# A change to a kernel

A Trainium2 kernel in raw Bass. Each change is traced through the code before it is run; then its result is given, and at the end why.

## The inputs

From the reference program:

~~~python
D_MODEL = 1024
BATCH = 1
SEQ = 1024
DEPTH = 1
D_MIX = D_MODEL
D_A = D_MIX // 2
D_B = D_MIX - D_A
HEAD_DIM = 64
N_GROUPS_A = D_A // HEAD_DIM
N_GROUPS_B = D_B // HEAD_DIM
K_SHORT = 3
K_CONFORMER = 31
K_FFN = 3
D_FF = 2816
D_IN = 3 * D_A + 2 * D_B
RMS_EPS = 1e-6
LN_EPS = 1e-5
DEPTH_2 = 2
N_A = DEPTH_2 // 2
N_B = DEPTH_2 - N_A
EXPAND = 2
A_WIDTH = EXPAND * D_MODEL
POOL_WINDOWS = (2, 4, 8, 16)
N_POOL_GROUPS = len(POOL_WINDOWS)
GROUP_WIDTH = A_WIDTH // N_POOL_GROUPS
N_HEADS = D_MODEL // HEAD_DIM
N_KV_HEADS = max(1, N_HEADS // 8)
GQA_GROUPS = N_HEADS // N_KV_HEADS
B_WIDTH = N_HEADS * HEAD_DIM
WINDOW = 128
BLOCK = 128
N_BUCKETS = 32
MAX_DISTANCE = 128
EPS = 1e-6
NEG_INF = -1e30
_drawn_inputs = setup_inputs
def setup_inputs(seed=0):
    out = dict(first_inputs(seed))
    for name, value in second_inputs(seed + 1).items():
        if name != "x":
            out[name + "_2"] = value
    return out
def setup_inputs(seed=0):
    import zlib
    import numpy as np
    out = dict(_drawn_inputs(seed))
    spreads = {}
    factors = {'conv_b_b': 4.085,
     'ln_b_b': 7.492,
     'norm_g_2': 4.152,
     'ada_b_2': 3.799,
     'a_scale_2': 3.038,
     'kv_norm_g_2': 8.0,
     'kv_ada_b_2': 8.0,
     'b_sinks_2': 64.0,
     'rel_bias_2': 3.25}
    for name, (base, spread) in spreads.items():
        noise = np.random.default_rng([zlib.crc32(name.encode()), seed]).standard_normal(out[name].shape)
        drawn = base * np.exp(spread * noise) if base else spread * noise
        out[name] = __import__('jax').numpy.asarray(drawn.astype(out[name].dtype))
    for name, factor in factors.items():
        out[name] = (out[name] * factor).astype(out[name].dtype)
    return out
~~~

## The kernel

This version passes the check below. Parts that the changes do not touch are left out, as marked.

~~~python
import math
from contextlib import ExitStack
import concourse.bass as bass
from concourse import mybir
P = 128
D = 1024
S = 1024
HALF = S // 2
KT = D // P
DM = 512
MT = DM // P
DFF = 2816
FT = DFF // P
TAPS = 31
POOL_WINDOWS = (2, 4, 8, 16)
GROUPS = len(POOL_WINDOWS)
HEADS, HD = 16, 64
BLOCK = 128
NB = S // BLOCK
# ... lines 20 to 24 left out
for _name, _n in (("mix_g", KT), ("conv_a", 3 * MT), ("conv_b", TAPS * MT), ("conv_b_b", MT), ("ln_g", MT),
                  ("ln_b", MT), ("ffn_g", KT), ("conv_ffn", 3 * FT), ("fin1_g", KT), ("norm2_g", 2 * KT),
# ... lines 27 to 30 left out
NADA = 64
SHIFT0, SCALE0, GATE0, SHIFT1, SCALE1, GATE1, SHIFTKV, SCALEKV = 0, 8, 16, 24, 32, 40, 48, 56
HEAD_ORDER = [4 * q + o for q in range(HEADS // 4) for o in (0, 2, 1, 3)]
PAIR_PLACES = ([n % 3 for n in range(14)]
               + [2] + [0, 1, 2] * 10 + [0, 1]
               + [0, 1, 2, 0, 1, 2, 1] * GROUPS)
SLAB_PLACE = [2 * p + h for p in PAIR_PLACES for h in (0, 1)]
SLAB_PLACE += [0, 1] + [4]
SLAB_PLACE += [2 * p + h for p in (1, 0, 2, 0, 2, 0, 1, 2, 0, 1, 2, 0) for h in (0, 1)]
# ... lines 40 to 45 stand in the diff
POOL_TILE = FFN_TILE + 4 + 24 * FFN_LOOPS + 20
ATT_TILE = POOL_TILE + 56 * GROUPS
Q_TILE = ATT_TILE + 6
Z_TILE = Q_TILE + 16
def slab_ends():
    ends, t = [], 0
    def products(slabs, crossed=True):
        nonlocal t
        for n in range(slabs):
            ends.append(t + ((3 + n) if crossed else 2 * (n + 1)))
        t += 2 * slabs
    def down():
        nonlocal t
        t += 16
        ends.extend([t, t])
    for _ in range(4):
        products(2)
    products(12, False)
# ... lines 64 to 72 stand in the diff
        t += 4
        products(2, False)
        t += 16
        downs = [t, t]
        t += 4
        t += 16
        ends.extend(downs + [t, t])
    products(2), products(1, False), products(2)
    products(6, False)
    for n in (0, 0, 1, 0, 1, 0):
        down() if n else products(2, False)
# ... lines 84 to 86 left out
def refill_after(g, per=0, times=1):
    need = []
    for i in range(times):
        at = g + (per[0] * i if per else 0)
        older = [o for o in range(at) if SLAB_PLACE[o] == SLAB_PLACE[at]]
# ... lines 92 to 98 left out
def build(nc, x_in, vec_in, slab_in, ada_in, c_in, rel_in, sink_in, row_scratch, skew_scratch, out):
# ... lines 100 to 102 left out
    with root:
        def sb(scope, name, shape, dt=f32):
            return scope.enter_context(nc.sbuf_tensor(name, shape, dt))
        def sem(name):
            return root.enter_context(nc.semaphore(name))
        X = sb(root, "stream", [P, KT, S])
        HH = sb(root, "norm_hi", [P, KT, S], f32r)
        HL = sb(root, "norm_lo", [P, KT, S], f32r)
        WH = [sb(root, f"w_hi{n}", [P, 1024], f32r) for n in range(6)]
        WL = [sb(root, f"w_lo{n}", [P, 1024], f32r) for n in range(6)]
        RAW = [sb(root, f"w_raw{n}", [P, 1024]) for n in range(2)]
# ... lines 114 to 123 left out
        top = sb(root, "top", [P, 4, 4])
        neg_top = sb(root, "neg_top", [P, 4, 4])
        sink_gap = sb(root, "sink_gap", [P, 4, 4])
        sink_exp = sb(root, "sink_exp", [P, 4, 4])
        total = sb(root, "total", [P, 4, 4])
        with ExitStack() as s:
            MYH = [sb(s, f"mix_y_hi{n}", [P, 2, S], f32r) for n in range(2)]
            MYL = [sb(s, f"mix_y_lo{n}", [P, 2, S], f32r) for n in range(2)]
            UB = [sb(s, f"glu{n}", [P, 1056]) for n in range(5)]
# ... lines 133 to 140 stand in the diff
            SUM_PLAIN = sb(s, "sum_plain", [P, S])
        with ExitStack() as s:
            PH = sb(s, "pooled_hi", [P, 4, S], f32r)
            PL = sb(s, "pooled_lo", [P, 4, S], f32r)
            SZ = sb(s, "pool_gate", [P, 2, S])
            GYH = sb(s, "pool_y_hi", [P, 2, S], f32r)
            GYL = sb(s, "pool_y_lo", [P, 2, S], f32r)
            T = [sb(s, f"temp{n}", [P, 1044]) for n in range(3)]
        with ExitStack() as s:
            Q = sb(s, "q_then_o", [P, KT, S])
            KD = [sb(s, f"keys{n}", [P, S]) for n in range(2)]
            with ExitStack() as s2:
# ... lines 153 to 155 left out
            AYH = sb(s, "att_y_hi", [P, 2, S], f32r)
            AYL = sb(s, "att_y_lo", [P, 2, S], f32r)
            AZ = sb(s, "att_gate", [P, 2, S])
        V = [w[:, :].rearrange("p (b c) -> p b c", b=NB) for w in (WH[2], WL[2])]
        PT = [w[:, :].rearrange("p (k h q) -> p k (h q)", k=2, h=4) for w in (WH[3], WL[3])]
        VT = PB[0][:, :, :].rearrange("p a b -> p (a b)")
        psum = root.enter_context(nc.psum_tensor("psum", [P, 8, 512], f32))
        bank = [psum[:, n, :] for n in range(8)]
# ... lines 164 to 170 left out
        raw_ready = [sem(f"raw_ready{n}") for n in range(2)]
        w_hi_done, slab_ready = sem("w_hi_done"), sem("slab_ready")
        tiles = sem("tiles")
        act_read, dve_read = sem("act_read"), sem("dve_read")
# ... lines 175 to 187 left out
        f_conv, f_silu, f_mul, f_hi, f_lo = (sem(n) for n in ("f_conv", "f_silu", "f_mul", "f_hi", "f_lo"))
        c_loaded, c_ready, ada_loaded, ada_summed, ada_read = (
            sem(n) for n in ("c_loaded", "c_ready", "ada_loaded", "ada_summed", "ada_read"))
# ... lines 191 to 198 left out
        def hs(half):
            return slice(HALF * half, HALF * half + HALF)
        def body(t, half=None):
# ... lines 202 to 206 left out
        MIX, FFN, FIN1, POOL, KV, ATT, FIN2 = range(7)
        SUMS_BEFORE = {FFN: 0, FIN1: 1, KV: 2, FIN2: 3}
# ... lines 209 to 220 left out
        def sum_place(n, half):
            return SUM_PLAIN[:, hs(half)] if n == FIN1 else body(T[2], half)
        def piece(n, m):
            return body(T[1], m % 2) if n != ATT and m < 8 else slot(m)
        def gain(n, k):
# ... lines 226 to 233 left out
            at = KT * {POOL: 0, KV: 1, ATT: 2}[n] + k
            return gains[:, at:at + 1]
        def shift(n, k):
            if n not in (POOL, KV, ATT):
                return None
            at = {POOL: SHIFT0, KV: SHIFTKV, ATT: SHIFT1}[n] + k
            return mods[:, at:at + 1]
        block = root.enter_context(nc.Block())
        @block.sync
        def _(sp):
            sp.dma_start(vec[:, :], vec_in).then_inc(vec_ready, 16)
            for half in range(2):
                for k in range(0, KT, 2):
                    sp.dma_start(X[:, k:k + 2, hs(half)], x_in[:, k:k + 2, hs(half)]
                                 ).then_inc(x_ready[(8 * half + k) // 2], 16)
# ... lines 249 to 258 stand in the diff
            for half in range(2):
                for k in range(0, KT, 2):
                    sp.wait_ge(stream_normed, 16 + min(8 * half + k + 2, POOL_FROM))
                    if 8 * half + k + 2 > POOL_FROM:
                        sp.wait_ge(pool_normed, 8 * half + k + 2 - POOL_FROM)
                    sp.dma_start(out[:, k:k + 2, hs(half)], X[:, k:k + 2, hs(half)]).then_inc(out_done, 16)
            sp.wait_ge(out_done, 128)
        @block.gpsimd
        def _(gp):
            gp.wait_ge(setup_done, 1)
            def split(g, at, place, refill):
                if at >= 6:
                    gp.wait_ge(tiles, refill)
                gp.wait_ge(raw_ready[at % 2], 8 * (g - at % 2) + 16)
                nc.gpsimd.tensor_tensor(WH[place][:, :], RAW[at % 2][:, :], zero[:, :].to_broadcast([P, 1024]),
                                        ALU.add).then_inc(w_hi_done, 1)
                lower(g, at, place)
            def lower(g, at, place):
                gp.wait_ge(w_hi_done, g + 1)
                nc.gpsimd.tensor_tensor(WL[place][:, :], RAW[at % 2][:, :], WH[place][:, :].bitcast(f32),
                                        ALU.subtract).then_inc(slab_ready, 1)
            def lows(first, last):
                for g in range(first, last):
                    lower(g, g, SLAB_PLACE[g])
            def straight(first, last):
                for g in range(first, last):
                    split(g, g, SLAB_PLACE[g], refill_after(g))
# ... lines 286 to 300 left out
            for j in range(MT):
# ... lines 302 to 305 left out
                for half in range(2):
                    gp.wait_ge(act_read, 16 + 6 * j + 3 + half)
# ... lines 308 to 310 left out
                for half in range(2):
                    gp.wait_ge(my_hi, 2 * j + half + 1)
                    nc.gpsimd.tensor_tensor(MYL[j // 2][:, j % 2, hs(half)], body(T[0], half),
                                            MYH[j // 2][:, j % 2, hs(half)].bitcast(f32), ALU.subtract).then_inc(my_lo, 1)
# ... lines 315 to 357 left out
        def _(pe):
            def products(dst, terms):
                for n, (wh, wl, xh, xl) in enumerate(terms):
                    nc.tensor.matmul(dst, wh, xh, start=n == 0, stop=False)
                    nc.tensor.matmul(dst, wh, xl, start=False, stop=False)
                    last = nc.tensor.matmul(dst, wl, xh, start=False, stop=n == len(terms) - 1)
                return last
# ... lines 365 to 377 left out
            def slab_tile(t, place, half, at=None):
                terms = []
                for k in range(KT):
                    cols = slice(P * k, P * k + P)
                    terms.append((WH[place][:, cols], WL[place][:, cols], HH[:, k, hs(half)], HL[:, k, hs(half)]))
                products(bank[t % 4] if at is None else at, terms).then_inc(tiles, 1)
# ... lines 384 to 389 left out
            def gated_pair(t, g, norm, before=()):
                pe.wait_ge(slab_ready, g + 2)
                place = SLAB_PLACE[g]
                for half in range(2):
                    for reader, count in before:
                        pe.wait_ge(reader, count - 2 + 2 * half)
                    for k in range(KT):
# ... lines 397 to 400 left out
                        pe.wait_ge(lo_done, APPLIED_BEFORE[norm] + 8 * half + k + 1)
                        cols = slice(P * k, P * k + P)
                        xh, xl = HH[:, k, hs(half)], HL[:, k, hs(half)]
                        for n in range(2):
# ... lines 405 to 407 left out
                            last = nc.tensor.matmul(dst, wl, xh, start=False, stop=k == KT - 1)
                            if k == KT - 1:
                                last.then_inc(tiles, 1)
            def pair_job(t, g, place, own_base, before, crossed=True, part=range(4)):
                order = [(0, 0), (1, 0), (0, 1), (1, 1)] if crossed else [(0, 0), (0, 1), (1, 0), (1, 1)]
                for j in part:
                    n, half = order[j]
                    if j == 0:
                        pe.wait_ge(slab_ready, g + 1)
                    if n == 1 and order[j - 1][0] == 0 and j < 3:
                        pe.wait_ge(slab_ready, g + 2)
                    freed(j, act_read, own_base, before)
                    slab_tile(t + j, place + n, half)
            def down_job(t, g, place, own_base, before, yh, yl, norm=None, between=None):
                pe.wait_ge(slab_ready, g + 2)
                for j in range(16):
                    half, e = divmod(j, 8)
                    if between:
                        between(j)
                    if norm is not None and j == (13 if norm == POOL else 10):
                        stat(norm, 0)
                    freed(j, dve_read, own_base, before)
                    cols = slice(P * e, P * e + P)
                    products(bank[(t + j) % 4], [(WH[place + r][:, cols], WL[place + r][:, cols],
                                                  yh[:, r, hs(half)], yl[:, r, hs(half)]) for r in range(2)]
                             ).then_inc(tiles, 1)
# ... lines 434 to 436 left out
            for n in range(1, 4):
                pair_job(4 * n, 2 * n, SLAB_PLACE[2 * n], 4 * n, [(act_read, 4 * n)])
            for n in range(6):
                pair_job(16 + 4 * n, 8 + 2 * n, SLAB_PLACE[8 + 2 * n], 16 + 4 * n, [(act_read, 16 + 4 * n)],
                         crossed=False)
            def ln_sums(n, m):
                if (n, m) == (0, 4):
                    pe.wait_ge(conv_done, MT)
                    for half in range(2):
                        for j in range(MT):
                            last = nc.tensor.matmul(bank[4 + half], ones[:, :], body(UB[(j + 4) % 5], half),
                                                    start=j == 0, stop=j == MT - 1)
                        last.then_inc(ln_sum, 1)
                if (n, m) in ((0, 12), (1, 2)):
                    half = n
                    pe.wait_ge(ln_added, 3 * half + 3)
                    nc.tensor.matmul(bank[4 + half], ones[:, :], body(T[2], half), start=True, stop=True
                                     ).then_inc(ln_var, 1)
            def out_between(n, m):
                ln_sums(n, m)
                if m % 8 == 0:
                    pe.wait_ge(my_lo, 4 * n + (4 if n < 2 else 2 + 2 * (m // 8)))
            for n in range(4):
                down_job(OUT_TILE + 16 * n, 20 + 2 * n, SLAB_PLACE[20 + 2 * n], 16 * n,
# ... lines 461 to 470 stand in the diff
                    for j, (n, half) in enumerate(order):
# ... lines 472 to 494 stand in the diff
                    pe.wait_ge(slab_ready, g + n + 1)
                    for half in range(2):
                        pe.wait_ge(reader, count + half)
                        slab_tile(j + half, SLAB_PLACE[POOL_SLAB + n], half)
                if first_turn:
                    gated_pair(0, g, POOL, [(dve_read, d)])
                    pe.wait_ge(slab_ready, g + 3)
                    for half in range(2):
                        pe.wait_ge(act_read, a + 1 + 2 * half)
                        slab_tile(4 + half, SLAB_PLACE[POOL_SLAB + 2], half)
                    input_slab(3, 6, act_read, a + 3)
                else:
                    for n in range(4):
                        if n < 2:
                            input_slab(n, 2 * n, dve_read, d - 3 + 2 * n)
                        else:
                            input_slab(n, 2 * n, act_read, a + 2 * n - 3)
                for n in range(2):
                    input_slab(4 + n, 8 + 2 * n, act_read, a + 8 + 2 * n - 3)
                def group_product(j, first, before):
                    place = SLAB_PLACE[POOL_SLAB + 6 + first // 2]
                    for m, (e, half) in enumerate([(0, 0), (1, 0), (0, 1), (1, 1)]):
                        pe.wait_ge(before[0], before[1] - 3 + m)
                        terms = []
                        for k in range(4):
                            cols = slice(256 * k + P * e, 256 * k + P * e + P)
                            terms.append((WH[place][:, cols], WL[place][:, cols], PH[:, k, hs(half)], PL[:, k, hs(half)]))
                        products(bank[(j + m) % 4], terms).then_inc(tiles, 1)
                pe.wait_ge(slab_ready, g + 8)
# ... lines 524 to 527 left out
                def down(n, j, first):
                    pe.wait_ge(slab_ready, g + n + 2)
                    place = SLAB_PLACE[POOL_SLAB + n]
                    for m in range(16):
                        half, e = divmod(m, 8)
                        if e == 0:
                            pe.wait_ge(gy_lo, 8 * i + (0 if first else 4) + 2 * half + 2)
                        if last_turn and not first and m == 10:
                            stat(KV, 0)
                        if first and m < 4:
                            pe.wait_ge(act_read, a + 16 - 3 + m)
                        else:
                            pe.wait_ge(dve_read, d + (4 if first else 24) + m - 3)
                        cols = slice(P * e, P * e + P)
                        products(bank[(j + m) % 4], [(WH[place + r][:, cols], WL[place + r][:, cols],
                                                      GYH[:, r, hs(half)], GYL[:, r, hs(half)])
                                                     for r in range(2)]).then_inc(tiles, 1)
# ... lines 545 to 553 left out
            pe.wait_ge(slab_ready, g + 3)
            for half in range(2):
                pe.wait_ge(act_read, 192 + 4 + half - 3)
                slab_tile(t + 4 + half, SLAB_PLACE[g + 2], half)
            def query_pair(n, part=range(4)):
                g = ATT_SLAB + 3 + 2 * n
                pair_job(Q_TILE + 4 * n, g, SLAB_PLACE[g], 198 + 4 * n, [(act_read, 198 + 4 * n)],
                         crossed=False, part=part)
# ... lines 562 to 565 left out
            for b in range(NB):
                last = nc.tensor.transpose(bank[4 + b // 4][:, P * (b % 4):P * (b % 4) + P],
                                           VT[:, P * b:P * b + P], ident[:, :])
                if b % 4 == 3:
                    last.then_inc(v_turned, 1)
            query_pair(3, (0,))
            pe.wait_ge(v_split, 2)
            def first_gate(j):
                pe.wait_ge(slab_ready, ATT_SLAB + 11 + j // 2 + 1)
# ... lines 575 to 580 left out
            def scores(u):
# ... lines 582 to 586 left out
                for pos in range(4):
                    rows = slice(HD * (pos // 2), HD * (pos // 2) + HD)
                    dst = bank[4 + 2 * (u % 2) + pos // 2]
                    last = nc.tensor.matmul(dst[:, 256 * (pos % 2) + lo:256 * (pos % 2) + 256],
                                            Q[rows, q_tile + pos % 2, BLOCK * blk:BLOCK * blk + BLOCK],
                                            KD[group][rows, keys], start=True, stop=True)
                last.then_inc(scored, 1)
            def turn(u):
                pe.wait_ge(normed, u + 1)
                for chunk in range(first_chunk(u), 2):
                    if u:
                        pe.wait_ge(turned_split, chunks(u - 1, chunk + 1))
                    for pos in range(4):
                        last = nc.tensor.transpose(bank[chunk][:, P * pos:P * pos + P],
                                                   PB[u % 4][:, pos, BLOCK * chunk:BLOCK * chunk + BLOCK], ident[:, :])
                    last.then_inc(turned, 1)
            def mix_values(u):
                _, blk, _ = quad(u)
# ... lines 605 to 611 left out
                products(bank[2 + u % 2], terms).then_inc(mixed, 1)
            for u in range(32 + 4):
# ... lines 614 to 621 left out
                if 3 <= u < 35:
                    if u == 3:
                        pe.wait_ge(act_read, 214)
# ... lines 625 to 638 left out
            for j in range(32):
                half, n, e = j // 16, j // 8 % 2, j % 8
                if j in (0, 8):
                    pe.wait_ge(ay_lo, 6 + 2 * n)
                    pe.wait_ge(slab_ready, g + 2 * n + 2)
# ... lines 644 to 646 left out
                place, cols = SLAB_PLACE[g + 2 * n], slice(P * e, P * e + P)
                yh, yl = ((AYH, AYL), (HH, HL))[n]
                products(bank[(t + j) % 4], [(WH[place + r][:, cols], WL[place + r][:, cols],
                                              yh[:, r, hs(half)], yl[:, r, hs(half)]) for r in range(2)]
                         ).then_inc(tiles, 1)
            stat(FIN2, 1)
        @block.scalar
        def _(act):
            loads = [0]
            def weight_hi(g, at, place, refill):
                if refill is not None:
                    act.wait_ge(tiles, refill)
                act.wait_ge(raw_ready[at % 2], 8 * (g - at % 2) + 16)
                nc.scalar.copy(WH[place][:, :], RAW[at % 2][:, :]).then_inc(w_hi_done, 1)
# ... lines 661 to 663 left out
            def square(n, m):
# ... lines 665 to 672 left out
                at = 14 * SUMS_BEFORE[n] + 7 * half
                if k >= 2:
                    act.wait_ge(sum_done, at + k - 2 + (1 if k == 2 else 0))
                elif half == 1:
                    act.wait_ge(sum_done, at + k - 1)
# ... lines 678 to 697 left out
            def hi(n, m):
                half, k = divmod(m, 8)
                act.wait_ge(norm_done, APPLIED_BEFORE[n] + m + 1)
                if shift(n, k) is None:
                    nc.scalar.copy(HH[:, k, hs(half)], piece(n, m)).then_inc(hi_done, 1)
# ... lines 703 to 705 left out
            def norm_after_down(n, reads):
                for m in range(16):
                    act.wait_ge(dve_read, reads + m + 1)
# ... lines 709 to 719 left out
            def read_tile(t, dst, func=ACT.Copy, scale=1.0):
                count, b = t if isinstance(t, tuple) else (t, t % 4)
                act.wait_ge(tiles, count + 1)
                nc.scalar.activation(dst, bank[b], func, scale=scale).then_inc(act_read, 1)
# ... lines 724 to 753 left out
            for j in range(MT):
# ... lines 755 to 769 left out
                for half in range(2):
                    act.wait_ge(my_done, 2 * j + half + 1)
                    nc.scalar.copy(MYH[j // 2][:, j % 2, hs(half)], body(T[0], half)).then_inc(my_hi, 1)
# ... lines 773 to 784 left out
            for m, (half, j) in enumerate(LN_ORDER):
                if m % 4 == 0:
                    act.wait_ge(tiles, OUT_TILE + 16 * (1 + j // 2))
# ... lines 788 to 792 left out
                nc.scalar.copy(MYH[j // 2][:, j % 2, hs(half)], c).then_inc(my_hi, 1)
            norm_after_down(FFN, 48)
            weight_his(30, 34)
            act.wait_ge(tiles, FFN_TILE)
            act.dma_start(ADA[:, 0:ADA_FIRST, :], ada_in[0:ADA_FIRST, :, :].rearrange("s p n -> p s n")
                          ).then_inc(ada_loaded, 16)
            act.dma_start(c_act[:, :], c_in).then_inc(c_loaded, 16)
            def ffn_tile(f, t, b0, free_slot, place, y_free, refill=None):
                for n, (T_n, half) in enumerate(((0, 0), (1, 0), (0, 1), (1, 1))):
                    if free_slot:
                        act.wait_ge(f_conv if T_n == 0 else f_mul, f)
                    read_tile((t + n, (b0 + n) % 4), body(T[T_n], half))
                if refill:
                    refill()
                act.wait_ge(f_conv, f + 1)
                nc.scalar.activation(ACC, ACC, ACT.Silu).then_inc(f_silu, 1)
                act.wait_ge(tiles, y_free)
                act.wait_ge(f_mul, f + 1)
                nc.scalar.copy(FYH[:, place, :], ACC).then_inc(f_hi, 1)
            act.wait_ge(lo_done, APPLIED_BEFORE[FFN] + 16)
# ... lines 813 to 819 stand in the diff
                        weight_hi(n + 6 * i, n, SLAB_PLACE[n], end)
                refill(6, 2, t)
                ffn_tile(2 * i + 1, t, FFN_TILE + 4, True, 1, t, lambda: refill(8, 2, t + 4))
# ... lines 823 to 830 stand in the diff
            act.wait_ge(f_conv, FT)
            nc.scalar.activation(ACC, ACC, ACT.Silu).then_inc(f_silu, 1)
            for half in range(2):
# ... lines 834 to 840 stand in the diff
                square(FIN1, m)
                square_gained(m)
                if m == 2:
                    load_roots()
                if m == 11:
                    mean_root(POOL, 0)
            for m in range(16):
                hi(POOL, m)
                if m == 5:
                    mean_root(POOL, 1)
                if m in (7, 9):
                    weight_his(POOL_SLAB + m - 5, POOL_SLAB + m - 3)
            for half in range(2):
                mean_root(FIN1, half)
            act.wait_ge(lo_done, APPLIED_BEFORE[POOL] + 16)
            def pool_turn(g, first_turn=False):
                t, d = POOL_TILE + 56 * g, 240 + 40 * g
                def refill(n, end):
                    weight_hi(POOL_SLAB + n + 14 * g, POOL_SLAB + n, SLAB_PLACE[POOL_SLAB + n], t + end)
                if not first_turn:
                    for n in range(2, 6):
                        refill(n, 0)
                for n in range(4):
                    for half in range(2):
                        act.wait_ge(p_done, 4 * g + n + 1)
                        at = n + 2 * half if first_turn and n < 2 else 2 * n + half
# ... lines 867 to 870 left out
                    act.wait_ge(tiles, t - 16)
                    act.wait_ge(p_done, 4 * g + n + 2)
                    src = T[1]
                    nc.scalar.copy(PH[:, n, :], body(src)).then_inc(p_hi, 1)
                for n in range(2):
                    act.wait_ge(dve_read, d - 16)
# ... lines 877 to 880 left out
                def y_his(first, base, free):
                    act.wait_ge(tiles, free)
                    for m, (e, half) in enumerate(((0, 0), (1, 0), (0, 1), (1, 1))):
                        act.wait_ge(dve_read, base + m + 1)
                        nc.scalar.copy(GYH[:, e, hs(half)], body(T[1 + e], half)).then_inc(gy_hi, 1)
                y_his(0, d, t)
                for n in range(2):
                    act.wait_ge(dve_read, d + 4)
# ... lines 889 to 898 left out
            act.wait_ge(tiles, ATT_TILE)
# ... lines 900 to 913 left out
            for m in range(16):
                if m % 8 == 0:
                    act.wait_ge(tiles, ATT_TILE + 5 + m // 8)
# ... lines 917 to 924 left out
            for n in range(2):
                act.wait_ge(v_turned, n + 1)
                nc.scalar.copy(WH[2][:, 512 * n:512 * n + 512], bank[4 + n]).then_inc(v_hi, 1)
            for u in range(32 + 4):
# ... lines 929 to 942 left out
                if 3 <= u < 35:
                    w = u - 3
                    for chunk in range(first_chunk(w), 2):
# ... lines 946 to 948 left out
                        nc.scalar.copy(PT[0][:, chunk, :], bank[chunk]).then_inc(turned_hi, 1)
# ... lines 950 to 962 left out
            for n in range(4):
# ... lines 964 to 969 left out
                if n:
                    act.wait_ge(tiles, Z_TILE + (48 if n == 3 else 8 + 16 + 20 * (n - 1)))
                for e in range(2):
                    act.wait_ge(az_done, 2 * n + e + 1)
                    nc.scalar.copy((HH if n == 3 else AYH)[:, e, :], Q[:, 2 * n + e, :]).then_inc(ay_hi, 1)
                t += 4 if n == 0 else 20
            act.wait_ge(az_done, 8)
            for m in range(16):
                act.wait_ge(dve_read, 432 + 16 * (m // 8) + 8 + m % 8 + 1)
# ... lines 979 to 990 left out
        def _(dve):
# ... lines 992 to 1059 left out
            def add_down(t, b0, d, gate=None, behind=None):
                dve.wait_ge(dve_read, d)
                for j in range(16):
                    half, e = divmod(j, 8)
                    dve.wait_ge(tiles, t + j + 1)
                    part = X[:, e, hs(half)]
                    src = bank[(b0 + j) % 4]
                    if gate is None:
                        ins = nc.vector.tensor_tensor(part, src, part, ALU.add)
                    else:
                        ins = nc.vector.scalar_tensor_tensor(part, src, mods[:, gate + e:gate + e + 1], part,
                                                             ALU.mult, ALU.add)
                    ins.then_inc(dve_read, 1)
                    if behind:
                        behind(j)
# ... lines 1075 to 1091 left out
            first = 0
            for n in range(1, BLOCK + 1):
                if n == BLOCK or bucket_of(n) != bucket_of(first):
                    b = bucket_of(first)
                    last = nc.vector.tensor_copy(by_distance[:, 2 * BLOCK - n:2 * BLOCK - first],
                                                 rel[:, b:b + 1].to_broadcast([HEADS, n - first]))
                    first = n
            last.then_inc(distance_done, 1)
# ... lines 1100 to 1119 left out
            for j in range(MT):
                for half in range(2):
                    dve.wait_ge(act_read, 4 * j + 2 * half + 2)
# ... lines 1123 to 1127 left out
            for j in range(MT):
# ... lines 1129 to 1137 left out
                for half in range(2):
                    dve.wait_ge(act_read, 16 + 6 * j + 5 + half)
# ... lines 1140 to 1145 left out
            def add_out(n, behind=None):
                if n:
                    dve.wait_ge(dve_read, 16 * n)
                for m in range(16):
                    half, e = divmod(m, 8)
                    dve.wait_ge(tiles, OUT_TILE + 16 * n + m + 1)
                    part = X[:, e, hs(half)]
                    nc.vector.tensor_tensor(part, bank[(OUT_TILE + m) % 4], part, ALU.add).then_inc(dve_read, 1)
                    if behind:
                        behind(m)
            def centre(m):
# ... lines 1157 to 1159 left out
                nc.vector.scalar_tensor_tensor(c, bank[4 + half], -1.0 / DM, c, ALU.mult, ALU.add).then_inc(ln_centred, 1)
# ... lines 1161 to 1169 left out
            def ln_low(m):
                half, j = LN_ORDER[m]
                dve.wait_ge(my_hi, 8 + m + 1)
                nc.vector.tensor_tensor(MYL[j // 2][:, j % 2, hs(half)], body(UB[(j + 4) % 5], half),
                                        MYH[j // 2][:, j % 2, hs(half)].bitcast(f32), ALU.subtract).then_inc(my_lo, 1)
# ... lines 1175 to 1203 left out
            def ffn_conv(f, a, first_step, taps, free=True, last=False):
                if free:
                    dve.wait_ge(f_lo, f)
                dve.wait_ge(act_read, a + (2 if last else 3))
# ... lines 1208 to 1213 left out
                nc.vector.scalar_tensor_tensor(ACC, T[0][:, 17:17 + S], taps(2), ACC, ALU.mult, ALU.add
                                               ).then_inc(f_conv, 1)
                dve.wait_ge(f_silu, f + 1)
                if last:
                    return
                dve.wait_ge(act_read, a + 4)
                nc.vector.tensor_tensor(ACC, ACC, body(T[1]), ALU.mult).then_inc(f_mul, 1)
            def ffn_lo(f, place):
                dve.wait_ge(f_hi, f + 1)
                nc.vector.tensor_tensor(FYL[:, place, :], ACC, FYH[:, place, :].bitcast(f32), ALU.subtract
                                        ).then_inc(f_lo, 1)
            def ffn_w(f):
                return lambda n: v("conv_ffn", 3 * f + n)
            def ada_products(turn, at, count):
                dve.wait_ge(ada_loaded, 16 * turn + 16)
                dve.wait_ge(ada_read, turn + 1)
                for n in range(count):
                    ins = nc.vector.tensor_tensor_reduce(out=ADA[:, n, :], in0=ADA[:, n, :], in1=c_act[:, :], scale=1.0,
                                                         scalar=0.0, op0=ALU.mult, op1=ALU.add,
                                                         accum_out=ada_sum[:, n:n + 1])
                ins.then_inc(ada_summed, 1)
                dve.wait_ge(ada_summed, turn + 1)
                nc.vector.tensor_tensor(mods[:, bass.ds(at, count)], ada_sum[:, 0:count],
                                        vec[:, bass.ds(VEC["ada_b"] + at, count)], ALU.add).then_inc(ada_read, 1)
            ffn_conv(0, 40, steps[0], ffn_w(0), False)
            ffn_lo(0, 0)
# ... lines 1240 to 1255 stand in the diff
                                        (2 * KT, SCALE1, VEC["norm2_g"] + KT)):
                nc.vector.scalar_tensor_tensor(gains[:, at:at + KT], mods[:, scale:scale + KT], 1.0,
                                               vec[:, base_col:base_col + KT], ALU.add, ALU.mult).then_inc(gains_done, 1)
            dve.wait_ge(gains_done, 3)
            nc.vector.tensor_tensor(gains[:, 0:KT], gains[:, 0:KT], vec[:, VEC["fin1_g"]:VEC["fin1_g"] + KT], ALU.mult
                                    ).then_inc(gains_done, 1)
            dve.wait_ge(gains_done, 4)
            ffn_conv(FT - 1, 124, steps[0], ffn_w(FT - 1), last=True)
            steps[0] += 2
            for half in range(2):
                y = bank[6 + half]
# ... lines 1267 to 1275 stand in the diff
                if k:
                    dve.wait_ge(gained_square, m + 1)
                    if k > 1:
                        dve.wait_ge(gained_sum, 7 * half + k - 1)
                    nc.vector.tensor_tensor(dst, SQ_GAINED[:, hs(0)] if k == 1 else dst, SQ_GAINED[:, hs(m % 2)], ALU.add
                                            ).then_inc(gained_sum, 1)
            def join_sums(half):
                dve.wait_ge(gained_sum, 7 * half + 7)
                dve.wait_ge(sum_done, 14 * SUMS_BEFORE[FIN1] + 7 * half + 7)
                nc.vector.scalar_tensor_tensor(body(T[2], half), SUM_PLAIN[:, hs(half)], 1e-6, body(T[2], half),
                                               ALU.mult, ALU.add).then_inc(sums_joined, 1)
            def behind_last(j):
# ... lines 1288 to 1291 left out
                if j == 14:
                    rstd(POOL, 0)
            add_down(POOL_TILE - 16, POOL_TILE, 224, behind=behind_last)
            scaled(POOL, 0)
            add_gained(14)
            scaled(POOL, 1)
            low(POOL, 0)
            add_gained(15)
            join_sums(1)
            apply(POOL, 2)
            for g in range(GROUPS):
                w = POOL_WINDOWS[g]
                t, a, d = POOL_TILE + 56 * g, 128 + 16 * g, 240 + 40 * g
                for n in range(4):
                    dve.wait_ge(act_read, a + 2 * n + 2)
# ... lines 1307 to 1322 left out
                    nc.vector.tensor_tensor(T[1][:, 16:16 + edge], T[1][:, 16:16 + edge], T[0][:, 16:16 + edge],
                                            ALU.subtract).then_inc(p_done, 1)
# ... lines 1325 to 1332 left out
                def group_y(first, t0, gates_read, d0):
                    for half in range(2):
                        for e in range(2):
                            m = 2 * half + e
                            dve.wait_ge(tiles, t0 + m + 1)
                            dve.wait_ge(act_read, gates_read)
                            nc.vector.scalar_tensor_tensor(body(T[1 + e], half), bank[m], v("a_scale", 4 * g + first + e),
                                                           SZ[:, e, hs(half)], ALU.mult, ALU.mult).then_inc(dve_read, 1)
                        for e in range(2):
                            m = 2 * half + e
                            dve.wait_ge(gy_hi, 8 * g + 2 * first + m + 1)
                            nc.vector.tensor_tensor(GYL[:, e, hs(half)], body(T[1 + e], half),
                                                    GYH[:, e, hs(half)].bitcast(f32), ALU.subtract).then_inc(gy_lo, 1)
# ... lines 1346 to 1352 left out
                add_down(t + 40, 0, d + 24, GATE0,
                         behind=(lambda j: apply_early(KV, j)) if g == GROUPS - 1 else None)
# ... lines 1355 to 1357 left out
            for n in range(2):
                dve.wait_ge(v_hi, n + 1)
                cols = slice(512 * n, 512 * n + 512)
# ... lines 1361 to 1363 left out
            def soften(u):
# ... lines 1365 to 1380 left out
                nc.vector.tensor_tensor(sink_gap[:, r, :], sink, top[:, r, :], ALU.subtract).then_inc(gap_done, 1)
            for u in range(32 + 3):
# ... lines 1383 to 1389 left out
                if u >= 3:
                    w = u - 3
                    for chunk in range(first_chunk(w), 2):
                        dve.wait_ge(turned_hi, chunks(w, chunk + 1))
                        nc.vector.tensor_tensor(PT[1][:, chunk, :], bank[chunk], PT[0][:, chunk, :].bitcast(f32),
                                                ALU.subtract).then_inc(turned_split, 1)
            dve.wait_ge(o_read, 32)
            t, d = Z_TILE, 400
            def gated(n):
                for e in range(2):
                    dve.wait_ge(act_read, 214 + 4 * n + 2 * e + 2)
# ... lines 1401 to 1409 left out
            for n in range(1, 3):
                gated(n)
                first = Z_TILE + 8 + 20 * (n - 1)
# ... lines 1413 to 1416 left out
            first = Z_TILE + 48
            for j in range(32):
                half, e = j // 16, j % 8
                if j % 8 == 0:
                    dve.wait_ge(dve_read, 432 + j)
                dve.wait_ge(tiles, first + j + 1)
                part = X[:, e, hs(half)]
                nc.vector.scalar_tensor_tensor(part, bank[(first + j) % 4], mods[:, GATE1 + e:GATE1 + e + 1], part,
                                               ALU.mult, ALU.add).then_inc(dve_read, 1)
# ... lines 1426 to 1513 left out
~~~

## The check

Each version is built for the chip and then run in the instruction-level simulator with its race detector on. The run must end, and the outputs must be finite and agree with the reference within bounds. A version can fail by a data race, a semaphore race, a deadlock, NaN or inf, wrong values, a read of memory that it has not written, or a refusal by the build. The simulator fills memory that was never written with NaN and refuses most reads of bytes that still belong to an earlier tile.

## Change 1, to the kernel above

~~~diff
--- before.py
+++ after.py
@@ -40,6 +40,7 @@
 NSLAB = len(SLAB_PLACE)
 FFN_SLAB, POOL_SLAB, ATT_SLAB = 28, 94, 150
 FFN_LOOPS = 10
+LAST_GATE = POOL_SLAB - 6
 ADA_FIRST = NADA - 6 * FFN_LOOPS
 OUT_TILE = 16 + 24
 FFN_TILE = OUT_TILE + 4 * 16
@@ -64,9 +65,9 @@
     for _ in range(4):
         down()
     products(2)
-    for _ in range(FFN_LOOPS):
+    for _ in range(FFN_LOOPS - 1):
         products(2), products(2), down()
-    products(2, False), down()
+    products(2), products(2), products(2, False), down(), down()
     for _ in range(GROUPS):
         products(2), products(2, False), products(2, False)
         ends.extend([t + 4, t + 4 + 4 + 16 + 4])
@@ -133,8 +134,8 @@
             rel = sb(s, "rel", [HEADS, BUCKETS])
             by_distance = sb(s, "by_distance", [HEADS, RLEN])
         with ExitStack() as s:
-            FYH = sb(s, "ffn_y_hi", [P, 2, S], f32r)
-            FYL = sb(s, "ffn_y_lo", [P, 2, S], f32r)
+            FYH = sb(s, "ffn_y_hi", [P, 4, S], f32r)
+            FYL = sb(s, "ffn_y_lo", [P, 4, S], f32r)
             ADA = sb(s, "ada_raw", [P, 6, 1024])
             c_act = sb(s, "c_act", [P, D])
             SQ_GAINED = sb(s, "squares_gained", [P, S])
@@ -249,10 +250,15 @@
                 if half == 0:
                     for n in range(2):
                         sp.dma_start(RAW[n][:, :], slab_in[n, :, :]).then_inc(raw_ready[n], 16)
-            with sp.Fori(1, NSLAB // 2) as i:
-                for n in range(2):
-                    sp.wait_ge(slab_ready, 2 * i + n - 1)
-                    sp.dma_start(RAW[n][:, :], slab_in[2 * i + n, :, :]).then_inc(raw_ready[n], 16)
+            def load_slabs(first, last, ahead=0):
+                with sp.Fori(first // 2, last // 2) as i:
+                    for n in range(2):
+                        sp.wait_ge(slab_ready, 2 * i + n - 1)
+                        sp.dma_start(RAW[n][:, :], slab_in[2 * i + n + ahead, :, :]).then_inc(raw_ready[n], 16)
+            load_slabs(2, LAST_GATE)
+            load_slabs(LAST_GATE, LAST_GATE + 2, 2)
+            load_slabs(LAST_GATE + 2, LAST_GATE + 4, -2)
+            load_slabs(LAST_GATE + 4, NSLAB)
             if NSLAB % 2:
                 sp.wait_ge(slab_ready, NSLAB - 2)
                 sp.dma_start(RAW[0][:, :], slab_in[NSLAB - 1, :, :]).then_inc(raw_ready[0], 16)
@@ -461,10 +467,9 @@
                          [(dve_read, 16 * n)] if n else [(act_read, 40)], MYH[n % 2], MYL[n % 2],
                          norm=FFN if n == 3 else None, between=lambda m, n=n: out_between(n, m))
             gated_pair(FFN_TILE, FFN_SLAB, FFN, [(dve_read, 64)])
-            with pe.Fori(0, FFN_LOOPS) as i:
+            def ffn_pairs(i):
                 t, g, a, d = FFN_TILE + 4 + 24 * i, FFN_SLAB + 2 + 6 * i, 44 + 8 * i, 64 + 16 * i
                 at = FFN_SLAB + 2
-                pair_job_t = FFN_TILE + 4
                 for m in range(2):
                     before = [(act_read, 44), (dve_read, d)] if m == 0 else [(act_read, a + 4)]
                     order = [(0, 0), (1, 0), (0, 1), (1, 1)]
@@ -472,23 +477,30 @@
                         if half == 0:
                             pe.wait_ge(slab_ready, g + 2 * m + n + 1)
                         freed(j, act_read, a + 4 * m, before)
-                        slab_tile(pair_job_t + 4 * m + j, SLAB_PLACE[at + 2 * m] + n, half)
+                        slab_tile(FFN_TILE + 4 + 4 * m + j, SLAB_PLACE[at + 2 * m] + n, half)
+            with pe.Fori(0, FFN_LOOPS - 1) as i:
+                ffn_pairs(i)
+                g, a, d = FFN_SLAB + 2 + 6 * i, 44 + 8 * i, 64 + 16 * i
                 pe.wait_ge(f_lo, 2 * i + 2)
                 pe.wait_ge(slab_ready, g + 6)
                 for j in range(16):
                     half, e = divmod(j, 8)
                     freed(j, dve_read, d, [(act_read, a + 8)])
                     cols = slice(P * e, P * e + P)
-                    place = SLAB_PLACE[at + 4]
-                    products(bank[(pair_job_t + j) % 4], [(WH[place + r][:, cols], WL[place + r][:, cols],
-                                                           FYH[:, r, hs(half)], FYL[:, r, hs(half)])
-                                                          for r in range(2)]).then_inc(tiles, 1)
-            t, g = POOL_TILE - 20, POOL_SLAB - 4
-            pair_job(t, g, SLAB_PLACE[g], 124, [(dve_read, 224)], crossed=False)
+                    place = SLAB_PLACE[FFN_SLAB + 6]
+                    products(bank[(FFN_TILE + 4 + j) % 4], [(WH[place + r][:, cols], WL[place + r][:, cols],
+                                                             FYH[:, r, hs(half)], FYL[:, r, hs(half)])
+                                                            for r in range(2)]).then_inc(tiles, 1)
+            ffn_pairs(FFN_LOOPS - 1)
+            t, g = POOL_TILE - 36, LAST_GATE
+            pair_job(t, g, SLAB_PLACE[g], 124, [(act_read, 124)], crossed=False)
+            pe.wait_ge(f_lo, FT - 2)
+            down_job(t + 4, g + 2, SLAB_PLACE[g + 2], 208, [(act_read, 128)], FYH, FYL)
             def last_y(m):
                 if m % 8 == 0:
                     pe.wait_ge(f_lo, FT + m // 8)
-            down_job(t + 4, g + 2, SLAB_PLACE[g + 2], 224, [(act_read, 128)], FYH, FYL, norm=POOL, between=last_y)
+            down_job(t + 20, g + 4, SLAB_PLACE[g + 4], 224, [(dve_read, 224)], FYH[:, 2:4, :], FYL[:, 2:4, :],
+                     norm=POOL, between=last_y)
             def pool_turn(i, first_turn=False, last_turn=False):
                 g, a, d = POOL_SLAB + 14 * i, 128 + 16 * i, 240 + 40 * i
                 def input_slab(n, j, reader, count):
@@ -813,7 +825,7 @@
             ffn_tile(0, FFN_TILE, FFN_TILE, False, 0, FFN_TILE)
             act.wait_ge(c_loaded, 16)
             nc.scalar.activation(c_act[:, :], c_act[:, :], ACT.Silu).then_inc(c_ready, 1)
-            with act.Fori(0, FFN_LOOPS) as i:
+            def ffn_turn(i, last=False):
                 t = FFN_TILE + 4 + 24 * i
                 def refill(first, count, end):
                     for n in range(FFN_SLAB + first, FFN_SLAB + first + count):
@@ -823,8 +835,12 @@
                 act.wait_ge(ada_summed, i + 1)
                 act.dma_start(ADA[:, :, :], ada_in[bass.ds(6 * i + ADA_FIRST, 6), :, :].rearrange("s p n -> p s n")
                               ).then_inc(ada_loaded, 16)
-                ffn_tile(2 * i + 2, t + 4, FFN_TILE + 8, True, 0, t + 24, lambda: refill(10, 2, t + 8))
-            t = POOL_TILE - 20
+                ffn_tile(2 * i + 2, t + 4, FFN_TILE + 8, True, 2 if last else 0, t if last else t + 24,
+                         lambda: refill(10, 2, t + 8))
+            with act.Fori(0, FFN_LOOPS - 1) as i:
+                ffn_turn(i)
+            ffn_turn(FFN_LOOPS - 1, True)
+            t = POOL_TILE - 36
             for half in range(2):
                 act.wait_ge(f_conv, FT - 1)
                 read_tile(t + half, body(T[0], half))
@@ -834,7 +850,7 @@
                 act.wait_ge(f_mul, FT - 1)
                 read_tile(t + 2 + half, body(T[1], half))
                 act.wait_ge(f_mul, FT + half)
-                nc.scalar.copy(FYH[:, 1, hs(half)], bank[6 + half]).then_inc(f_hi, 1)
+                nc.scalar.copy(FYH[:, 3, hs(half)], bank[6 + half]).then_inc(f_hi, 1)
             weight_his(POOL_SLAB, POOL_SLAB + 2)
             for m in range(16):
                 act.wait_ge(dve_read, 224 + m + 1)
@@ -1240,16 +1256,20 @@
             dve.wait_ge(c_ready, 1)
             ada_products(0, 0, ADA_FIRST)
             base = steps[0] + 2
-            with dve.Fori(0, FFN_LOOPS) as i:
+            def ffn_turn(i, last=False):
                 a = 44 + 8 * i
                 def loop_w(odd):
                     return lambda n: vec[:, bass.ds(VEC["conv_ffn"] + 3 + 3 * odd + n + 6 * i, 1)]
                 ffn_conv(2 * i + 1, a, base + 4 * i, loop_w(0))
                 ffn_lo(2 * i + 1, 1)
                 ffn_conv(2 * i + 2, a + 4, base + 4 * i + 2, loop_w(1))
-                add_down(FFN_TILE + 12 + 24 * i, FFN_TILE, 64 + 16 * i)
-                ffn_lo(2 * i + 2, 0)
+                if not last:
+                    add_down(FFN_TILE + 12 + 24 * i, FFN_TILE, 64 + 16 * i)
+                ffn_lo(2 * i + 2, 2 if last else 0)
                 ada_products(i + 1, 6 * i + ADA_FIRST, 6)
+            with dve.Fori(0, FFN_LOOPS - 1) as i:
+                ffn_turn(i)
+            ffn_turn(FFN_LOOPS - 1, True)
             steps[0] = base + 4 * FFN_LOOPS
             dve.wait_ge(ada_read, FFN_LOOPS + 2)
             for at, scale, base_col in ((0, SCALE0, VEC["norm2_g"]), (KT, SCALEKV, VEC["kv_g"]),
@@ -1267,9 +1287,10 @@
                 dve.wait_ge(act_read, 126 + half + 1)
                 nc.vector.tensor_tensor(y, y, body(T[1], half), ALU.mult).then_inc(f_mul, 1)
                 dve.wait_ge(f_hi, FT + half)
-                nc.vector.tensor_tensor(FYL[:, 1, hs(half)], y, FYH[:, 1, hs(half)].bitcast(f32), ALU.subtract
+                nc.vector.tensor_tensor(FYL[:, 3, hs(half)], y, FYH[:, 3, hs(half)].bitcast(f32), ALU.subtract
                                         ).then_inc(f_lo, 1)
             dve.wait_ge(f_lo, FT + 1)
+            add_down(POOL_TILE - 32, POOL_TILE, 208)
             def add_gained(m):
                 half, k = divmod(m, 8)
                 dst = body(T[2], half)
~~~

### Trace

1. Hunks in order.
 - `LAST_GATE = POOL_SLAB - 6` = 88.
 - `slab_ends`: last FFN trip reordered to three pairs, then two downs.
 - `FYH`, `FYL` grow from `[P, 2, S]` to `[P, 4, S]`.
 - SP: `load_slabs` swaps slabs 88/89 with 90/91.
 - PE: `ffn_pairs`; nine looped trips, a peeled tenth, last pair, two `down_job`s; banks 0 to 3, `tiles`, `slab_ready`, `f_lo`.
 - ACT: `ffn_turn` with a peeled trip, `FYH` places 2 and 3, t = `POOL_TILE - 36`.
 - DVE: `ffn_turn`, `FYL` places 2 and 3, `add_down(POOL_TILE - 32, POOL_TILE, 208)`.

2. Slab order. `SLAB_PLACE` has 75 pairs, then 3, then 24: NSLAB = 177. `load_slabs(2, 88)` runs i = 1..43; `load_slabs(88, 90, 2)` runs i = 44 and reads slab_in[90], [91]; `load_slabs(90, 92, -2)` runs i = 45 and reads [88], [89]; the last runs i = 46..87, slabs 92..175, and the `NSLAB % 2` tail loads 176. Position order of `raw_ready` and `slab_ready` is unchanged.

3. Weight places. Pairs 42..46 (slabs 84, 86, 88, 90, 92) have places 0, 1, 2, 0, 1 as pairs. The last gate pair now sits in place pair 2, down 9 in 0, the last down in 1. On trip i = 9, t = 104 + 4 + 216 = 324. `refill(6, 2, t)` fills 88/89 after tile 324, when down 8 has left that place; `refill(8, 2, t + 4)` fills 90/91 after 328, when pair 84 is done; `refill(10, 2, t + 8)` fills 92/93 after 332, when pair 86 is done. All three refills are safe.

4. Tiles. PE makes 324..327, 328..331, the last pair 332..335 (`POOL_TILE - 36` = 332), down 9 at 336..351, the last down at 352..367, then POOL_TILE = 368. `slab_ends` advances 4 + 4 + 4 + 16 + 16 from 324 to 368, so the two agree.

5. Read counts. Nine loop trips take `dve_read` from 64 to 208; the new `add_down(336, 368, 208)` takes it to 224, the last to 240, as pool's d = 240 expects. `act_read` at i = 9: a = 116, f = 19 ends at 120, f = 20 at 124, the last pair at 128. `pair_job(..., 124, [(act_read, 124)])` matches. Banks: (336 + j) % 4 and (368 + j) % 4 agree. The body of `freed` is left out; its arguments agree with these counts.

6. Could the order hang? DVE reaches the new `add_down` after `dve.wait_ge(f_lo, FT + 1)`, which needs ACT's f = 21 copies. ACT makes these before `weight_his(POOL_SLAB, POOL_SLAB + 2)`, whose place is released by down 9 at tile 352. PE starts down 9 on `f_lo` >= 20 and on `act_read`, so tile 352 needs only PE and DVE. No cycle appears.

7. FYH places. f = 18 is in place 0 (loop i = 8), f = 19 in place 1, f = 20 in place 2 and f = 21 in place 3. Down 9 reads 0 and 1; the last down reads `FYH[:, 2:4, :]`. The peeled f = 20 copy's own `tiles` wait asks for 324, but place 2 has no earlier reader in this phase. Each byte is written under its name before it is read.

8. Space, since the two tensors grew by 8 KiB each per partition. Root tensors that are printed: X, HH, HL 3 × 32768 = 98304; WH and WL 49152; RAW 8192; sum 155648 bytes. FFN scope, complete in the printed text: FYH 16384, FYL 16384, ADA 24576, c_act 4096, SQ_GAINED 4096, SUM_PLAIN 4096; sum 69632. Pool scope: PH 16384, PL 16384, SZ 8192, GYH 8192, GYL 8192, T 3 × 4176 = 12528; sum 69872. The FFN scope stays below the pool scope's size, which the passing version already allocates. A refusal for space is thus not expected.

9. What does T share bytes with? The scopes open and close one after another, so their tensors reuse one region: pool plus root is already 225520 bytes, and the Trainium skill's SBUF page gives 224 KiB (229376 bytes) physical per partition. T is made in the pool scope, yet the FFN phase uses it: `read_tile((t + n, (b0 + n) % 4), body(T[T_n], half))`. Offsets from the region's start: T[0] 57344..61520, T[1] 61536..65712, T[2] 65728..69904.
 Before the change, the FFN scope ended at 16384 + 24576 + 12288 = 53248, below T.
 Now FYH 0..16384, FYL ..32768, ADA ..57344, c_act 57344..61440, SQ_GAINED 61440..65536, SUM_PLAIN 65536..69632. All three last tensors lie on T.

10. Could another placement avoid this? FFN scope plus T is 69632 + 12528 = 82160 bytes, while 229376 - 155648 = 73728 remain at most, before the left-out root tensors. At least 8432 bytes must overlap whatever address the allocator picks. Stack reuse puts the overlap on c_act first.

11. Is the overlap ordered by any wait? ACT issues `act.dma_start(c_act[:, :], c_in).then_inc(c_loaded, 16)`, then runs `ffn_tile(0, FFN_TILE, FFN_TILE, False, 0, FFN_TILE)`, which writes `body(T[0], half)` with free_slot False. Only afterwards comes `act.wait_ge(c_loaded, 16)`. The DMA's write of c_act and ACT's write of T[0] touch the same bytes with no wait between them. The `lo_done` wait in front does not count this DMA. Issue order on ACT's queue does not help: the Trainium skill's DMA page says only the full completion increment shows the data has landed. DVE's `ffn_conv(0, ...)` reads T[0] too, waiting on `act_read` and not on `c_loaded`.

12. Later consequences. `Silu` on c_act writes T[0]'s bytes while DVE's first conv may read them: another unordered pair. T[0] loads of f = 1 overwrite c_act before all ada products have used it, so `mods` would be wrong. In the pool norm, SUM_PLAIN and SQ_GAINED collide with `body(T[2], half)` and T[1], which `add_gained` and `join_sums` use together.

13. Weighing. Slab order, counts, places and banks hold. The fault is the memory overlap made by the larger FYH and FYL. It is met at the first FFN tile, as an unordered DMA write against ACT's write on T[0]; wrong values would follow later. A data race is forecast as the first failure.

Verdict before the run: it fails with a data race (chance of passing: 4 in 100).

### Result

The version failed with a data race.

~~~text
RaceCondition: Single-core race (core 0)
WRITE(temp0) without proper synchronization with prior op WRITE(c_act) that updates c_loaded to 16, but this WRITE only waited on c_loaded >= 0. The prior op is SDMA packets on HWDGE queue of Activation (qActDynamicHW) engines 0,1,2,3,4,5,6,7,8,9,10,11,12,13,14,15 (#5 on engine 0).
Prior Instruction I-8313 : ACT DMACopy out=[dt.float32@c_act_set:[[1024, 128], [1, 1024]]] in=[dt.float32@in_c_set:[[1024, 128], [1, 1024]]] queue=qActDynamicHW mode=Copy oob_is_err=True cce_op=AluOpType.bypass single_packet=False ant_dge_precooked=True  update:S[c_loaded]+=16
Current Instruction I-8316 : ACT Activation wait:S[tiles]>=105 out=[dt.float32@temp0_set+16:[[1044, 128], [1, 512]]] in=[dt.float32@psum_set:[[4096, 128], [1, 512]], 0, 1, 0] func=ActivationFunctionType.Copy  update:S[act_read]++1
~~~

## Trying a fix

Step 11 found it, on step 9's offsets: I-8313 is the c_act DMA updating c_loaded, I-8316 is the first read_tile into temp0 (FFN_TILE 104, tiles>=105). The larger FYH and FYL must stop pushing c_act, SQ_GAINED and SUM_PLAIN onto T; HH and HL can hold the last two y places.

~~~diff
--- before.py
+++ after.py
@@ -135,6 +135,8 @@
             by_distance = sb(s, "by_distance", [HEADS, RLEN])
         with ExitStack() as s:
-            FYH = sb(s, "ffn_y_hi", [P, 4, S], f32r)
-            FYL = sb(s, "ffn_y_lo", [P, 4, S], f32r)
+            FYH = sb(s, "ffn_y_hi", [P, 2, S], f32r)
+            FYL = sb(s, "ffn_y_lo", [P, 2, S], f32r)
+            YH = [y[:, n, :] for y in (FYH, HH) for n in range(2)]
+            YL = [y[:, n, :] for y in (FYL, HL) for n in range(2)]
             ADA = sb(s, "ada_raw", [P, 6, 1024])
             c_act = sb(s, "c_act", [P, D])
@@ -500,5 +502,5 @@
                 if m % 8 == 0:
                     pe.wait_ge(f_lo, FT + m // 8)
-            down_job(t + 20, g + 4, SLAB_PLACE[g + 4], 224, [(dve_read, 224)], FYH[:, 2:4, :], FYL[:, 2:4, :],
+            down_job(t + 20, g + 4, SLAB_PLACE[g + 4], 224, [(dve_read, 224)], HH, HL,
                      norm=POOL, between=last_y)
             def pool_turn(i, first_turn=False, last_turn=False):
@@ -821,5 +823,5 @@
                 act.wait_ge(tiles, y_free)
                 act.wait_ge(f_mul, f + 1)
-                nc.scalar.copy(FYH[:, place, :], ACC).then_inc(f_hi, 1)
+                nc.scalar.copy(YH[place], ACC).then_inc(f_hi, 1)
             act.wait_ge(lo_done, APPLIED_BEFORE[FFN] + 16)
             ffn_tile(0, FFN_TILE, FFN_TILE, False, 0, FFN_TILE)
@@ -836,5 +838,5 @@
                 act.dma_start(ADA[:, :, :], ada_in[bass.ds(6 * i + ADA_FIRST, 6), :, :].rearrange("s p n -> p s n")
                               ).then_inc(ada_loaded, 16)
-                ffn_tile(2 * i + 2, t + 4, FFN_TILE + 8, True, 2 if last else 0, t if last else t + 24,
+                ffn_tile(2 * i + 2, t + 4, FFN_TILE + 8, True, 2 if last else 0, t + 12 if last else t + 24,
                          lambda: refill(10, 2, t + 8))
             with act.Fori(0, FFN_LOOPS - 1) as i:
@@ -851,5 +853,5 @@
                 read_tile(t + 2 + half, body(T[1], half))
                 act.wait_ge(f_mul, FT + half)
-                nc.scalar.copy(FYH[:, 3, hs(half)], bank[6 + half]).then_inc(f_hi, 1)
+                nc.scalar.copy(YH[3][:, hs(half)], bank[6 + half]).then_inc(f_hi, 1)
             weight_his(POOL_SLAB, POOL_SLAB + 2)
             for m in range(16):
@@ -1237,5 +1239,5 @@
             def ffn_lo(f, place):
                 dve.wait_ge(f_hi, f + 1)
-                nc.vector.tensor_tensor(FYL[:, place, :], ACC, FYH[:, place, :].bitcast(f32), ALU.subtract
+                nc.vector.tensor_tensor(YL[place], ACC, YH[place].bitcast(f32), ALU.subtract
                                         ).then_inc(f_lo, 1)
             def ffn_w(f):
@@ -1288,5 +1290,5 @@
                 nc.vector.tensor_tensor(y, y, body(T[1], half), ALU.mult).then_inc(f_mul, 1)
                 dve.wait_ge(f_hi, FT + half)
-                nc.vector.tensor_tensor(FYL[:, 3, hs(half)], y, FYH[:, 3, hs(half)].bitcast(f32), ALU.subtract
+                nc.vector.tensor_tensor(YL[3][:, hs(half)], y, YH[3][:, hs(half)].bitcast(f32), ALU.subtract
                                         ).then_inc(f_lo, 1)
             dve.wait_ge(f_lo, FT + 1)
~~~

The FFN scope returns to 53248 bytes, below T at 57344. HH and HL are last read by the gate pair 332..335; ACT now waits for 336 tiles, and that pair needs only act_read 124, so no cycle forms. POOL's writes to HH and HL follow dve_read 240. The main risk is a left-out line, such as slot or square, using HH or HL during the last down. A pass is likely. Chance of passing: 84 in 100.

The patched version passed the check.

The run confirms that the race is gone and that the counts and values hold in the simulator; the patched version was not run on a chip. The patch cures the fault. It gives up the larger `FYH` and `FYL` and the overlap of the f = 20 y copy with the last gate pair. "needs only act_read 124" is false: `pair_job` also waits on `slab_ready`. That POOL's `HL` writes follow `dve_read` 240 rested on left-out lines.

## Why change 1 failed

The deciding rule is that a write to bytes which a DMA issued before it also writes must be ordered after that DMA's completion, here by a wait, direct or through other waits, for its full increment. It is in the message, and the Trainium skill's DMA page says that only the full increment shows the data has landed, so a chip could be harmed too (not run).

Before the change only the layout protected these lines: the scope ended at 53248, below `T`.

The trace in hindsight. The forecast was right. Steps 9 and 11 decided it; step 9's layout assumed stack reuse, which the result bears out.

Step 6 is false in "needs only PE and DVE": from the fifth tile of down 9 DVE must read banks, and its `add_down` comes after the wait `f_lo, FT + 1`, which needs ACT's f = 21 copies. ACT makes them before `weight_his`, so no cycle follows.

Step 12 is false in "while DVE's first conv may read them": `ffn_tile(0)` waits for `f_conv` 1 before the `c_act` Silu. It is also false in "`add_gained` and `join_sums` use together": only `join_sums` pairs overlapping buffers; `SQ_GAINED` ends at 65536, `T[2]` starts at 65728. Its `mods` fault is real and absent from the patched version.

Step 8's list of the printed root tensors is incomplete: `top`, `neg_top`, `sink_gap`, `sink_exp` and `total` are printed too, 64 bytes each, so its 155648 and step 9's 225520 are 320 bytes short. Step 10's "at least 8432" still holds as a lower bound.

To carry over. When a tensor grows in a scope whose region a later scope reuses, lay out both in bytes and look for tensors of the later scope that the earlier phase already uses, as `T` is here.
